# A change to a kernel

A Trainium2 kernel in raw Bass. Each change is traced through the code before it is run; then its result is given, and at the end why.

## The inputs

From the reference program:

~~~python
D_MODEL = 1024
BATCH = 1
SEQ = 512
DEPTH = 2
N_MEM = 256
XA_HEADS = 4
XA_HD = D_MODEL // XA_HEADS
W_A = D_MODEL
H_A = 8
HD_A = W_A // H_A
CONV_A = 4
C_RG = 8.0
W_B = D_MODEL // 2
POOL_WINDOWS = (2, 4, 8, 16)
G_B = len(POOL_WINDOWS)
HD_B = W_B // G_B
IN_AB = 2 * W_A + W_B
OUT_AB = W_A + W_B
CONV_C = 31
D_FF = 3 * D_MODEL
CONV_F = 3
EPS = 1e-6
N_EVEN = (DEPTH + 1) // 2
N_ODD = DEPTH // 2
DEPTH_2 = 1
GRID_W = 64
HEAD_DIM = 64
RWKV_HEADS = 8
RWKV_WIDTH = RWKV_HEADS * HEAD_DIM
DECAY_RANK = 64
ICLR_RANK = 64
GATE_RANK = 128
NA_HEADS = 8
NA_WIDTH = NA_HEADS * HEAD_DIM
NA_MAX_WIN_ROWS = 8
NA_WIN_COLS = 16
N_GROUPS = 4
EXPERTS_PER_GROUP = 8
N_EXPERTS = N_GROUPS * EXPERTS_PER_GROUP
D_EXPERT = 256
TOP_K_IN_GROUP = 2
RMS_EPS = 1e-6
GN_EPS = 64e-5
NEG_INF = -1e30
RWKV_COLS = 3 * RWKV_WIDTH + 2 * DECAY_RANK + 2 * ICLR_RANK + GATE_RANK
NA_COLS = 3 * NA_WIDTH
GATE_COLS = 2 * D_MODEL
IN_COLS = RWKV_COLS + NA_COLS + GATE_COLS
def setup_inputs(seed=0):
    out = dict(first_inputs(seed))
    for name, value in second_inputs(seed + 1).items():
        if name != "x":
            out[name + "_2"] = value
    return out
def setup_inputs(seed=0):
    import zlib
    import numpy as np
    out = dict(_drawn_inputs(seed))
    spreads = {}
    factors = {'a_gate_x_b': 4.694,
     'a_gate_a_b': 8.0,
     'c_b_pw1': 3.386,
     'c_ln_b': 3.149,
     'xa_norm': 4.07,
     'xa_mem_norm': 2.908,
     'lnx_g_2': 2.937,
     'lnx_b_2': 6.447,
     'q_gain_2': 8.0,
     'k_gain_2': 8.0,
     'rpb_2': 7.654,
     'b_gate_2': 8.0,
     'b_router_group_2': 46.943,
     'b_router_expert_2': 3.135}
    for name, (base, spread) in spreads.items():
        noise = np.random.default_rng([zlib.crc32(name.encode()), seed]).standard_normal(out[name].shape)
        drawn = base * np.exp(spread * noise) if base else spread * noise
        out[name] = __import__('jax').numpy.asarray(drawn.astype(out[name].dtype))
    for name, factor in factors.items():
        out[name] = (out[name] * factor).astype(out[name].dtype)
    return out
~~~

## The kernel

This version passes the check below. Parts that the changes do not touch are left out, as marked.

~~~python
import itertools
import math
from contextlib import ExitStack
import numpy as np
import concourse.bass as bass
from concourse import mybir
F32 = mybir.dt.float32
F32R = mybir.dt.float32r
U8 = mybir.dt.uint8
U32 = mybir.dt.uint32
ALU = mybir.AluOpType
ACT = mybir.ActivationFunctionType
AX_X = mybir.AxisListType.X
P = 128
D = 1024
S = 512
# ... lines 17 to 28 left out
HEAD = 64
# ... lines 30 to 42 left out
LEVELS = 6
QUARTER = 32
C_GROUPS = 5
# ... lines 46 to 64 left out
    at, n = {}, 0
    for key, _, _ in _vector_names():
        at[key] = n
# ... lines 68 to 70 left out
        at[key] = n
        n += taps * width // P
    for key in ("q_gain", "k_gain"):
        at[key] = n
# ... lines 75 to 137 left out
def _conv_taps(w):
    p = np.arange(P)
    rows = np.zeros((P, KT, 4, C_GROUPS), np.float32)
# ... lines 141 to 144 left out
    same = (p[:, None] % QUARTER == np.arange(QUARTER)[None, :]).astype(np.float32)
# ... lines 146 to 155 left out
    at, n = {}, 0
    for k, v in arrays.items():
        at[k] = (n, v.shape[1])
        n += v.shape[1]
    return at, n
class Line:
    counting = True
    def __init__(self, sem, step=1):
        self.sem, self.step, self.count, self.value = sem, step, 0, {}
    def mark(self, *event):
        self.count += self.step
        assert self.value.get(event, self.count) == self.count, event
        self.value[event] = self.count
        return self.sem, self.step
    def at(self, *event):
        return self.sem, (self.value.get(event, self.step) if Line.counting else self.value[event])
# ... lines 172 to 174 left out
    def matmul(self, *args, **kw):
        return self
# ... lines 177 to 179 left out
    def then_inc(self, *args):
        return self
    def wait_ge(self, *args):
        return self
def build(nc, stream, vectors, consts, rconsts, x_in, mem_in, gates_w, group_w, lora_w,
# ... lines 185 to 187 left out
    def line(name, step=1):
        lines.append(Line(stack.enter_context(nc.semaphore(name)), step))
# ... lines 190 to 193 left out
    def sb(ctx, name, shape, dt=F32):
        one = ctx.enter_context(nc.sbuf_tensor(name, shape, dt))
        over = math.prod(shape[1:]) * (1 if dt == U8 else 4) % 64
        if 0 < over <= 32:
            ctx.enter_context(nc.sbuf_tensor(f"fill{next(fill)}", [P, 8], F32))
# ... lines 199 to 209 left out
    bank = [stack.enter_context(nc.psum_tensor(f"bank{i}", [P, S], F32)) for i in range(8)]
# ... lines 211 to 289 left out
    PREP_STEPS, DIR_STEPS, TAIL_STEPS, NEXT_AT = 8, 22, 5, 15
# ... lines 291 to 295 left out
        p_gain8 = sb(ph, "p_gain8", [P, 1])
    first_half.close()
    with ExitStack() as ph:
        rc_at, n_rc = _places(_rwkv_consts())
# ... lines 300 to 308 stand in the diff
        na_score = sb(ph, "na_score", [P, 4, S])
        na_pT = sb(ph, "na_pT", [P, 4, S])
        rw_tail = sb(ph, "rw_tail", [P, 2, S])
        na_bias = sb(ph, "na_bias", [P, 2, 10, GRID_W])
        na_out = sb(ph, "na_out", [P, S])
        na_stat = sb(ph, "na_stat", [P, 4, 64])
        for d in range(2):
            of_direction(d, "GA")
        for d in range(2):
            of_direction(d, "X", "LT")
        rw_rkv12 = []
        for part in range(2):
            for i in range(SLOTS):
                place_of = (i - mixers_at) % SLOTS, part
                if place_of in ((0, 1), (1, 0)):
                    rw_rkv12.append(sb(ph, f"rw_rkv{len(rw_rkv12) + 1}", [P, 3, S]))
                    of_direction(len(rw_rkv12) - 1, "U")
                else:
                    for names in {(0, 0): ("XT2",), (1, 1): ("UW",), (2, 0): ("MT2",), (2, 1): ("N", "S")}[place_of]:
# ... lines 328 to 341 stand in the diff
        rw_tokV2 = sb(ph, "rw_tok_V", [P, 2, 4, P])
        rw_up = sb(ph, "rw_lora_w", [P, 3, RW])
        rw_rkv0 = sb(ph, "rw_rkv0", [P, 3, S])
        rw_c = sb(ph, "rw_constants", [P, n_rc])
        rw_masks = sb(ph, "rw_level_masks", [P, 2 * LEVELS, HEAD], U8)
        na_qk = sb(ph, "na_qk", [P, 2, S])
        rw_omka = sb(ph, "rw_omka", [P, 4])
        for d in range(2):
            of_direction(d, "DC")
# ... lines 351 to 426 left out
    def take_bank(T, name, freed_by, *event):
        b = bank_turn[0] % 7
        assert bank_of.get(name, b) == b, name
        bank_turn[0] += 1
        if bank_freed[b]:
            T.wait_ge(*bank_freed[b][0].at(*bank_freed[b][1]))
        bank_freed[b] = (freed_by, event)
        bank_of[name] = b
        return bank[b]
    def held(*name):
        return bank[bank_of[name]]
# ... lines 438 to 453 left out
    def act_split(A, m):
# ... lines 455 to 457 left out
        A.activation(ring(m)["hi"][m % SLOTS][:, :], ring(m)["raw"][m % RAW][:, :], ACT.Copy).then_inc(*w_hi.mark(m))
# ... lines 459 to 468 left out
    def matmul(T, out_ap, lhsT, rhs, first=True, last=True):
        return T.matmul(out_ap, lhsT, rhs, start=first, stop=last, skip_group_check=True)
# ... lines 471 to 474 left out
    def project(T, n, cols, c, acts, tiles, b, done, event, ready=None, width=S, rest=None):
# ... lines 476 to 487 left out
        return V.scalar_tensor_tensor(out=out_ap, in0=in0, scalar=scalar, in1=in1, op0=op0, op1=op1)
    def ts(V, out_ap, a, s1, s2, op0, op1=None):
# ... lines 490 to 498 left out
    def act_norm_tile(A, i, j, x_ready, xg_free=None, square_free=None):
# ... lines 500 to 554 left out
    def pe_norm_sums(T, i):
# ... lines 556 to 560 left out
        matmul(T, bank[7][:, :], const("ones"), square[:, (KT - 1) % 2, :], False, True).then_inc(
            *pe_norm.mark(i, "sum"))
    def act_norm_root(A, i):
        A.wait_ge(*pe_norm.at(i, "sum"))
        A.activation(root[:, :], bank[7][:, :], ACT.Sqrt, scale=1.0 / D, bias=const("eps")).then_inc(
# ... lines 566 to 571 left out
    def pe_out(T, units, cols, acts, tiles, done, tag, i=None, ready=None, opened=None, after=None):
# ... lines 573 to 584 left out
    def act_out(A, units, cols, added, tag, i, xg_free, square_free, beside=None, after=None, taken=0):
# ... lines 586 to 597 left out
    def dve_out(V, units, cols, done, added, tag, i=None, bias=None, beside=None, after=None, taken=0):
# ... lines 599 to 615 left out
        if i is not None and i not in (6, 8):
# ... lines 617 to 742 left out
    def act_decay(A):
        A.wait_ge(*dve_ab.at("s"))
        A.activation(decay_e, decay_s, ACT.Exp, scale=-1.0).then_inc(*act_ab.mark("decay_exp"))
    def act_mixer(A):
# ... lines 747 to 762 left out
        def grouped(*gs):
            for g in gs:
                A.wait_ge(*dve_ab.at("grouped", g))
                A.activation(ab_y_hi[:, 4 + g, :], ab_tmp[g % 2][:, :], ACT.Copy).then_inc(*act_ab.mark("yb_hi", g))
        def multipliers(mine):
# ... lines 768 to 770 left out
            for h in mine:
                A.activation(ab_mult[h], ab_ga[:, h % 4, :], ACT.Tanh, scale=decay_pos[:, h:h + 1]).then_inc(
                    *act_ab.mark("tanh", h))
                A.activation(ab_ga[:, h % 4, :], ab_ga[:, h % 4, :], ACT.Exp, scale=decay_neg[:, h:h + 1]).then_inc(
# ... lines 775 to 1056 left out
    def pe_xa_stage(T, l):
# ... lines 1058 to 1064 left out
        def values(u):
# ... lines 1066 to 1068 left out
            for t in range(2):
                b = take_bank(T, (l, "v", u, t), dve_xa, l, "v", u, t)
                rows = slice(t * P, (t + 1) * P)
# ... lines 1072 to 1296 left out
    def sp_conformer(Y):
        Y.wait_ge(*pe_f.at(0, "x", 2, KT - 1))
        Y.dma_start(c_mem[:, :, :], mem_in).then_inc(*c_mem_load.mark("mem"))
        Y.dma_start(c_rows[:, :], conv_taps).then_inc(*c_rows_load.mark("rows"))
# ... lines 1301 to 1312 left out
    def pe_conformer(T):
# ... lines 1314 to 1319 left out
        def mean(j):
            T.wait_ge(*dve_c.at("h", j))
            matmul(T, bank[7][:, :], const("ones"), c_h[:, j, :], j == 0, j == KT - 1).then_inc(*pe_c.mark("mean", j))
# ... lines 1323 to 1350 left out
    def act_conformer(A):
# ... lines 1352 to 1371 left out
        A.activation(c_mu[:, :], bank[7][:, :], ACT.Copy, scale=1.0 / D).then_inc(*act_c.mark("mean"))
# ... lines 1373 to 1381 left out
        for j in range(KT):
# ... lines 1383 to 1385 left out
            A.activation(c_s_hi[:, j, :], c_h[:, j, :], ACT.Copy).then_inc(*act_c.mark("s_hi", j))
        act_out(A, units_of("pw2", 4), 2 * P, dve_c, ("x",), 4, pe_c.at("c2", KT - 1), None)
    def dve_conformer(V):
# ... lines 1389 to 1393 left out
        def weights(j):
            if j >= 2:
                V.wait_ge(*pe_c.at("conv", j - 2))
            else:
                V.wait_ge(*c_rows_load.at("rows"))
# ... lines 1399 to 1534 left out
    def pe_second(T, first):
# ... lines 1536 to 1544 left out
        for u in range(2):
# ... lines 1546 to 1548 left out
            for t in range(4):
                rows = slice(t * P, (t + 1) * P)
# ... lines 1551 to 1565 left out
        for m in range(2 * KT):
# ... lines 1567 to 1571 left out
            if m == FIRST_AT:
                T.wait_ge(*rw_const_load.at("up"))
# ... lines 1574 to 1576 left out
    def act_second(A, first):
        A.wait_ge(*x_spilled[0].at("x"))
        for s, (name, u, c, mu) in enumerate(p_shifts):
# ... lines 1580 to 1584 left out
            A.activation(shift_target(s), p_shift[:, s % 2, :], ACT.Copy, scale=p_mu0[:, mu:mu + 1]).then_inc(
# ... lines 1586 to 1619 left out
    def dve_second(V, first):
# ... lines 1621 to 1625 left out
        ts(V, p_gain8[:, :], vcol("q_gain"), HEAD ** -0.5, None, ALU.mult).then_inc(*dve_p.mark("gain8"))
# ... lines 1627 to 1670 left out
        for m in range(2 * KT):
# ... lines 1672 to 1680 left out
            if m == FIRST_AT:
                V.wait_ge(*rw_const_load.at("up"))
                V.tensor_copy(rw_masks[:, :, :].rearrange("p m c -> p (m c)"), rw_masks_f32).then_inc(
# ... lines 1684 to 1697 left out
    def side_by_side(quarter, tail, attention, first):
        heads, others, running, begun, step = [attention()], [], [(0, first)], 1, PREP_STEPS
        while heads or others or running:
            if begun < 4 and step == begun * NEXT_AT:
# ... lines 1702 to 1709 left out
            if step * 7 % 10 < 7:
                advance(heads)
            step += 1
    def steps(n):
        for step in range(n):
            yield
    def rconst(name):
        a, n = rc_at[name]
# ... lines 1718 to 1723 stand in the diff
        return ap.unsqueeze(1).to_broadcast([P, n, HEAD])
    def blocks(b, n):
        return b[:, 0:n * HEAD].rearrange("p (n c) -> p n c", c=HEAD)
    def fours(q):
        return slice(4 * q, 4 * q + 4)
    def quad(b):
        return b[:, :].rearrange("p (t c) -> p t c", t=4)
    def by_chunk(ap):
        return ap.rearrange("p (c t) -> p c t", t=CHUNK)
    def even_odd(ap):
        return ap.rearrange("p (i e) j -> p e i j", e=2)
    rw_masks_f32 = x[:, 3:5, :].rearrange("p a b -> p (a b)")[:, 0:2 * LEVELS * HEAD]
# ... lines 1736 to 1743 left out
    def wait_stored(E):
        for i in range(P_GATE + 2 * KT - STAGES, P_GATE + 2 * KT):
            E.wait_ge(*p_store[i % STAGES].at(i))
# ... lines 1747 to 1755 left out
    def sp_before_combine(Y):
        for d in range(2):
            Y.wait_ge(*pe_rw[d].at("UW", 3, 1))
# ... lines 1759 to 1769 left out
    def sp_first(Y):
# ... lines 1771 to 1773 left out
        Y.dma_start(rw_up[:, :, :], lora_w).then_inc(*rw_const_load.mark("up"))
# ... lines 1775 to 1780 left out
    def sp_mixers(Y):
# ... lines 1782 to 1795 left out
        def attention():
# ... lines 1797 to 1800 left out
            for t in range(4):
# ... lines 1802 to 1805 left out
                for half in range(2):
# ... lines 1807 to 1809 left out
                    for a in range(2):
                        for par in range(2):
                            at = 1 - a + 4 * (1 - half)
                            Y.dma_start(na_bias[a * HEAD:(a + 1) * HEAD, par, :, :],
                                        bias_na[2 * t + par, at:at + 10, :, :].rearrange("m q k -> q m k")).then_inc(
# ... lines 1815 to 1828 left out
        for step in range(PREP_STEPS):
            advance(first)
        side_by_side(quarter, tail, attention, first)
    def pe_parts(T):
        def quarter(t):
            return [key(t)] + [direction(t, d) for d in range(2)]
        def head_sums(T, b, squares):
            for i in range(4):
                mm = matmul(T, b[:, 2 * i:2 * i + 2], squares[:, i * P:(i + 1) * P], const("head_ones")[:, 0:P:HEAD])
            return mm
        def spread(T, b, columns):
            for i in range(4):
                for e in range(2):
                    mm = matmul(T, b[half_rows(e), i * P:(i + 1) * P],
                                columns[:, 2 * i + e:2 * i + e + 1].to_broadcast([P, HEAD]), const("ident"))
# ... lines 1844 to 1857 left out
            b = take_bank(T, ("kk_inv", t), dve_kk, "kk", t)
            T.wait_ge(*dve_kk.at("inv", t))
            mm = spread(T, b, kk_inv)
            mm.then_inc(*pe_kk.mark("inv", t))
# ... lines 1862 to 1869 stand in the diff
                b = take_bank(T, (name, t, d), by_act, name, t)
                matmul(T, b[:, :], rw_up[half_rows(d), m, t * P:(t + 1) * P], low[half_rows(d), :]).then_inc(
                    *done.mark(name, t))
            yield from steps(PREP_STEPS - 1 - d)
            b = take_bank(T, ("At", t, d), by_act, "At", t, 1)
            T.wait_ge(*by_dve.at("A", t))
# ... lines 1876 to 1881 stand in the diff
                    for q in range(2):
                        for e in range(2):
                            rows, c = half_rows(q ^ e), half_rows(2 * i + e)
                            mm = matmul(T, b[q][half_rows(e ^ cross), i * HEAD:(i + 1) * HEAD], lhs[rows, c],
                                        rhs[rows, c])
                        if i == 3:
                            mm.then_inc(*done.mark(name, t, q))
            def block_product(b, n, e, out_half, lhs, rhs):
# ... lines 1890 to 1900 stand in the diff
            for q in range(2):
                T.wait_ge(*by_dve.at("lak", t, q))
            for par in range(2):
                for i in range(4):
                    for e in range(2):
                        mm = matmul(T, b[half_rows(e), (4 * par + i) * HEAD:(4 * par + i + 1) * HEAD],
                                    one["U"][half_rows(e), block_at(par, e, i), :],
                                    rw_tokV[half_rows(e), i, par * HEAD:(par + 1) * HEAD])
            mm.then_inc(*done.mark("G", t))
# ... lines 1910 to 1916 stand in the diff
                    for e in range(2):
# ... lines 1918 to 1927 stand in the diff
                    T.wait_ge(*pool_rw[d].at(name, t))
                    for i in range(4):
                        mm = T.transpose(b[:, i * P:(i + 1) * P], src[:, i * P:(i + 1) * P], const("ident"))
                    mm.then_inc(*done.mark(name, t))
                T.wait_ge(*by_act.at("U", t, l))
                if l < LEVELS - 1:
                    b_x = take_bank(T, ("X", t, d, l), by_dve, "X", t, l)
                b = take_bank(T, ("XT", t, d, l), by_dve, "XT", t, l)
                for n in range(8):
                    for e in range(2):
                        if l < LEVELS - 1:
                            mx = block_product(b_x, n, e, 1 - e, XT, one["U"])
                        mm = block_product(b, n, e, e, one["U"], XT)
                if l < LEVELS - 1:
                    mx.then_inc(*done.mark("X", t, l))
                mm.then_inc(*done.mark("XT", t, l))
                yield
            T.wait_ge(*by_dve.at("XT", t, LEVELS - 1))
            T.wait_ge(*by_act.at("G", t))
            for par in range(2):
                b = take_bank(T, ("UW", t, d, par), by_act, "UW", t, par)
                for i in range(4):
                    for e in range(2):
                        mm = matmul(T, b[half_rows(e), i * P:(i + 1) * P], XT[half_rows(e), block_at(par, e, i), :],
                                    one["GA"][half_rows(e), par, i, :])
# ... lines 1953 to 1969 stand in the diff
                T.wait_ge(*(act_tail.at("y", t - 1) if t else act_norm.at(7, "root")))
            def y_within(q):
                T.wait_ge(*by_dve.at("Lrk", t, q))
# ... lines 1973 to 1991 stand in the diff
                b = take_bank(T, ("S", t, d, step), by_dve, "S", t, step)
                c = order[step]
                T.wait_ge(*by_dve.at("S", t, step - 1))
                for par in range(2):
# ... lines 1996 to 2003 stand in the diff
                for par in range(2):
                    hc = slice(par * HEAD, (par + 1) * HEAD)
                    o = slice(c * CHUNK, (c + 1) * CHUNK)
                    mm = matmul(T, bank[7][hc, o], one["S"][hc, c, :], R[hc, o], False, d == 1 and c == 7)
# ... lines 2008 to 2030 left out
        def attention():
            for u in range(8):
# ... lines 2033 to 2037 left out
                for i in na_order:
                    qt, hc = 2 * half + i % 2, half_rows(i // 2)
                    b = take_bank(T, ("na_s", u, i), dve_na, "score", u, i)
                    matmul(T, b[:, :], na_qk[hc, 0, qt * P:(qt + 1) * P], na_qk[hc, 1, :]).then_inc(
# ... lines 2042 to 2058 left out
                for k in range(4):
                    T.wait_ge(*act_na.at("pT", u, k))
                    for par in range(2):
                        hc = half_rows(par)
# ... lines 2063 to 2066 left out
    def act_parts(A):
        def quarter(t):
            return [key(t)] + [direction(t, d) for d in range(2)]
        def act_identities(t, d):
            one, done = rw[d], act_rw[d]
            A.activation(one["X"][:, :, :], repeated(rconst("ident2"), 8), ACT.Copy).then_inc(*done.mark("X", t))
            if t >= 2:
                A.wait_ge(*pe_rw[d].at("UW", t - 2, 1))
            A.activation(one["XT2"][:, t % 2], repeated(rconst("ident2"), 8), ACT.Copy).then_inc(*done.mark("XT", t))
        def key(t):
# ... lines 2077 to 2086 left out
            A.activation(rw_tokV2[:, t % 2], quad(held("tokV", t)), ACT.Copy).then_inc(*act_kk.mark("tokV", t))
        def direction(t, d):
            done, by_pe, by_dve = act_rw[d], pe_rw[d], dve_rw[d]
            one = rw[d]
# ... lines 2091 to 2093 left out
            dR, dA, dH = (t2, t3, t0) if d == 0 else (t1, t0, t3)
            A.wait_ge(*by_pe.at("lw", t))
            if t:
                A.wait_ge(*pool_rw[d].at("tokB", t - 1))
            A.activation(t0, held("lw", t, d)[:, :], ACT.Sigmoid, bias=vcol(w0, t)).then_inc(*done.mark("lw", t))
            A.wait_ge(*by_pe.at("a", t))
            A.activation(t1, held("a", t, d)[:, :], ACT.Sigmoid, bias=vcol(a0, t)).then_inc(*done.mark("a", t))
            yield from steps(3)
            if t:
                A.wait_ge(*pe_rw[d].at("U", t - 1, LEVELS - 1))
                act_identities(t, d)
            yield
            A.wait_ge(*by_dve.at("cumulative", t))
# ... lines 2107 to 2118 stand in the diff
            yield from steps(PREP_STEPS - 6 - d)
            if t == 0:
                A.wait_ge(*pe_p.at("logit", 2 * KT - 1))
                act_identities(t, d)
            A.wait_ge(*by_pe.at("At", t))
            if t:
                A.wait_ge(*by_pe.at("UW", t - 1, 1))
            for par in range(2):
# ... lines 2127 to 2135 stand in the diff
            A.activation(one["GA"][:, :, :, 0:HEAD], held("G", t, d)[:, :].rearrange("p (a t c) -> p a t c", a=2, t=4),
                         ACT.Copy).then_inc(*done.mark("G", t))
            for l in range(1, LEVELS):
                A.wait_ge(*by_pe.at("U", t, l))
                A.activation(one["U"][:, :, :], blocks(held("U", t, d, l), 8), ACT.Copy).then_inc(*done.mark("U", t, l))
                yield
                if l == 3 or l == 4:
                    name = ("tokB", "tokK")[l - 3]
                    A.wait_ge(*by_pe.at(name, t))
                    if t:
# ... lines 2146 to 2152 stand in the diff
                if t:
                    A.wait_ge(*by_pe.at("y", t - 1))
                A.activation(one["UW"][:, par, :, :], quad(held("UW", t, d, par)), ACT.Copy).then_inc(
                    *done.mark("UW", t, par))
            yield
            for step in range(8):
                yield
        def tail(t):
# ... lines 2161 to 2166 left out
            A.activation(rw_tail[:, 0, :], bank[7][:, :], ACT.Copy).then_inc(*act_tail.mark("y", t))
# ... lines 2168 to 2172 left out
            A.activation(tail_root, held("tail_var", t)[:, 0:8], ACT.Sqrt, scale=1.0 / HEAD,
                         bias=const("gn_eps")).then_inc(*act_tail.mark("root", t))
            if t == 3:
                A.wait_ge(*y_reload[0].at("y"))
                for k in range(3):
                    A.activation(mix_y_hi[:, k, :], y_tile(0, k), ACT.Copy).then_inc(*act_mix.mark("y_hi", 0, k))
            for step in range(TAIL_STEPS - 2):
                yield
        def attention():
            for u in range(8):
# ... lines 2183 to 2194 left out
                for k in range(4):
                    A.wait_ge(*pe_na.at("t", u, k))
                    A.activation(na_pT[:, k, :], held("na_t", u, k)[:, :], ACT.Copy).then_inc(
# ... lines 2198 to 2204 left out
                A.activation(na_out[:, 2 * P * half:2 * P * (half + 1)], held("na_o", u)[:, 0:2 * P], ACT.Copy).then_inc(
# ... lines 2206 to 2211 left out
    def dve_parts(V):
        def quarter(t):
            return [key(t)] + [direction(t, d) for d in range(2)]
        def key(t):
            V.wait_ge(*rkv_load[t % 3][1].at(t))
            ts(V, rw_kk[:, :], rkv_of(t)[1], vcol("k_k", t), None, ALU.mult).then_inc(*dve_kk.mark("k", t))
            for step in range(2):
# ... lines 2219 to 2222 left out
            V.wait_ge(*pe_kk.at("inv", t))
            V.tensor_tensor(rw_kk[:, :], rw_kk[:, :], held("kk_inv", t)[:, :], ALU.mult).then_inc(
                *dve_kk.mark("kk", t))
        def direction(t, d):
            done, by_pe, by_act = dve_rw[d], pe_rw[d], act_rw[d]
# ... lines 2228 to 2235 stand in the diff
            up, low = up_low[d]
            yield from steps(2 + d)
            V.wait_ge(*by_act.at("lw", t))
            ts(V, t0, t0, -float(np.exp(-0.5)), None, ALU.mult).then_inc(*done.mark("lw", t))
            V.wait_ge(*done.now())
            V.tensor_tensor_scan(t2, rconst("reset"), t0, 0.0, ALU.mult, ALU.add).then_inc(*done.mark("cumulative", t))
            yield
            V.wait_ge(*by_act.at("a", t))
            if t:
                V.wait_ge(*by_pe.at("tokK", t - 1))
                V.wait_ge(*pool_rw[d].at("tokB", t - 1))
            ts(V, Kh, t1, vcol("k_a", t), rw_omka[:, t:t + 1], ALU.mult, ALU.add).then_inc(*done.mark("kd0", t))
            V.wait_ge(*done.now())
            V.tensor_tensor(Kh, Kh, k_, ALU.mult).then_inc(*done.mark("kd", t))
            V.wait_ge(*done.at("cumulative", t))
            V.tensor_tensor(t3, t2, t0, ALU.subtract).then_inc(*done.mark("before", t))
            yield
            V.wait_ge(*dve_kk.at("kk", t))
            V.tensor_tensor(Bh, kk, t1, ALU.mult).then_inc(*done.mark("kka", t))
# ... lines 2255 to 2264 left out
            V.wait_ge(*by_act.at("R", t))
            V.tensor_tensor(R, R, r_, ALU.mult).then_inc(*done.mark("R", t))
            V.wait_ge(*by_act.at("A", t))
            stt(V, A_, A_, -1.0, kk, ALU.mult, ALU.mult).then_inc(*done.mark("A", t))
            yield
            V.wait_ge(*by_act.at("B", t))
            V.tensor_tensor(K, B, Kh, ALU.mult).then_inc(*done.mark("K", t))
# ... lines 2272 to 2303 stand in the diff
                                      blocks(held("X", t, d, l), 8)).then_inc(*done.mark("X", t, l))
                V.wait_ge(*by_pe.at("XT", t, l))
                V.copy_predicated(XT[:, :, :], repeated(rw_masks[:, 2 * l + up, :], 8),
                                  blocks(held("XT", t, d, l), 8)).then_inc(*done.mark("XT", t, l))
                yield
            yield
# ... lines 2310 to 2323 stand in the diff
            V.memset(St[:, order[0], :], 0.0).then_inc(*done.mark("S", t, -1))
            for step in range(7):
                yield
                c, c_next = order[step], order[step + 1]
                V.wait_ge(*by_pe.at("S", t, step))
                if step == 0:
                    V.wait_ge(*done.at("N", t, 1))
                V.tensor_tensor(St[:, c_next, :], held("S", t, d, step)[:, 0:HEAD], N_[:, c, :], ALU.add).then_inc(
                    *done.mark("S", t, step))
            yield
        def tail(t):
# ... lines 2335 to 2342 left out
            stt(V, yt, held("tail_sum", t)[:, :], -1.0 / HEAD, yt, ALU.mult, ALU.add).then_inc(
# ... lines 2344 to 2364 left out
        def attention():
            for u in range(8):
                yield
                for i in na_order:
                    st = na_stat[:, i, 0:4]
                    at = 2 - 2 * (i % 2)
                    rows = na_bias[:, i // 2, at:at + 8, :].rearrange("p m k -> p (m k)")
# ... lines 2372 to 2376 left out
                    V.tensor_tensor(na_score[:, i, :], held("na_s", u, i)[:, :], rows, ALU.add).then_inc(
# ... lines 2378 to 2394 left out
    def pool_parts(G):
        def quarter(t):
            return [direction(t, d) for d in range(2)]
        def pool_decays(t, d):
# ... lines 2399 to 2402 left out
            G.tensor_tensor(one["MT2"][:, t % 2], rconst("ident2").unsqueeze(1).to_broadcast([P, 8, HEAD]),
                            one["DC"][:, :].unsqueeze(2).to_broadcast([P, 8, HEAD]), ALU.mult).then_inc(
                *pool_rw[d].mark("MT", t))
        def direction(t, d):
            done, by_act, by_dve = pool_rw[d], act_rw[d], dve_rw[d]
            one = rw[d]
            Bh, Kh, ksum = one["Bh"][:, :], one["Kh"][:, :], rw_ksum[:, t % 2, :]
            dH = rw_temps[d][0 if d == 0 else 3]
            yield from steps(3 + d)
            G.wait_ge(*by_dve.at("kd", t))
            if t >= 2:
                G.wait_ge(*dve_tail.at("scaled", t - 2))
            if d == 1:
                G.wait_ge(*dve_rw[0].at("kd", t))
                G.tensor_tensor(ksum, rw[0]["Kh"][:, :], Kh, ALU.add).then_inc(*done.mark("ksum", t))
# ... lines 2418 to 2422 left out
            G.wait_ge(*by_act.at("H", t))
            G.wait_ge(*by_dve.at("K", t))
            if d == 0:
                G.wait_ge(*pool_rw[1].at("ksum", t))
            G.tensor_tensor(Kh, Kh, dH, ALU.mult).then_inc(*done.mark("tokK", t))
            G.wait_ge(*by_dve.at("B", t))
            G.tensor_tensor(Bh, Bh, dH, ALU.mult).then_inc(*done.mark("tokB", t))
# ... lines 2430 to 2453 left out
    def pe_combine(T):
# ... lines 2455 to 2469 left out
        for k in range(KT):
            if k == 2:
                T.wait_ge(*act_norm.at(8, "square", KT - 1))
                matmul(T, bank[7][:, :], const("ones"), square[:, (KT - 1) % 2, :], False, True).then_inc(
# ... lines 2474 to 2485 left out
    def act_combine(A):
        for side, name in enumerate(("o_rwkv", "o_na")):
# ... lines 2488 to 2492 left out
            for k in range(0 if side else 3, 4):
                A.activation(mix_y_hi[:, k, :], y_tile(side, k), ACT.Copy).then_inc(*act_mix.mark("y_hi", side, k))
            for half in range(2):
                if (side, half) != (0, 0):
                    act_take(A, place[(name, half)])
                if side:
                    for j in range(4 * half, 4 * half + 4):
                        A.wait_ge(*dve_mix.at("sum", j))
                        A.activation(mix_z_hi[:, j, :], mix_gate[:, j % 4, :], ACT.Copy).then_inc(
# ... lines 2502 to 2591 left out
        row = (3 * e + u) * P
# ... lines 2593 to 2599 left out
    def sp_experts(Y):
# ... lines 2601 to 2607 left out
        for t in range(4):
            Y.dma_start(h_rows[t * P:(t + 1) * P, :], row_of(t, slice(0, D))).then_inc(*h_store.mark(t))
# ... lines 2610 to 2632 left out
    def pe_rows_of_tile(T, j):
# ... lines 2634 to 2637 left out
        mm.then_inc(*pe_e.mark("rows", j))
# ... lines 2639 to 2721 left out
    def act_h_tile(A, j):
        if j >= 4:
            A.wait_ge(*pe_e.at("rows", j - 2))
# ... lines 2725 to 2727 left out
    def act_rows_of_tile(A, j):
        A.wait_ge(*pe_e.at("rows", j))
# ... lines 2730 to 2733 left out
    def act_turn_rows(A, k):
# ... lines 2735 to 2737 left out
        A.activation(e_h_turned[:, k % 2, 0:4, :], held("turn", k, 0)[:, :].rearrange("p (k c) -> p k c", k=4),
                     ACT.Copy).then_inc(*act_e.mark("h_turned", k, 0))
    def act_experts(A):
# ... lines 2741 to 2747 left out
        A.activation(r_g_tmp, r_g_tmp, ACT.Exp).then_inc(*act_e.mark("g_exp"))
        A.activation(r_w2, r_w2, ACT.Exp).then_inc(*act_e.mark("w2_exp"))
        A.wait_ge(*h_store.at(3))
        act_turn_rows(A, 0)
        for k in range(PAIRS + 1):
# ... lines 2753 to 2760 left out
            if k >= 1:
# ... lines 2762 to 2764 left out
                A.activation(e_y_row[:, (k - 1) % 2, 0:S], held("down", k - 1, 0)[:, :], ACT.Copy).then_inc(
# ... lines 2766 to 2819 left out
        for c, one in enumerate((r_one1, r_one2)):
# ... lines 2821 to 2824 left out
        V.tensor_tensor(r_both.rearrange("p e t -> p t e"), r_choice[0], r_choice[1], ALU.add).then_inc(*dve_e.mark("both"))
# ... lines 2826 to 2901 left out
            V.tensor_tensor(e_w_index[:, :, u], r_owner, econst("row")[:, u:u + 1].to_broadcast([P, SPARE]),
                            ALU.add).then_inc(*dve_e.mark("w_index", u))
# ... lines 2904 to 3053 left out
        for step in range(PREP_STEPS):
# ... lines 3055 to 3071 left out
        for one in lines:
# ... lines 3073 to 3084 left out
def _unit_arrays(inp):
# ... lines 3086 to 3099 left out
    for l in range(DEPTH):
        for m in "kvqo":
            w[f"w{m}{l}"] = pack(inp[f"xa_w{m}"][l], 2 * P)
        up = inp["f_w_up"][l]
# ... lines 3104 to 3182 left out
~~~

## The check

Each version is built for the chip and then run in the instruction-level simulator with its race detector on. The run must end, and the outputs must be finite and agree with the reference within bounds. A version can fail by a data race, a semaphore race, a deadlock, NaN or inf, wrong values, a read of memory that it has not written, or a refusal by the build. The simulator fills memory that was never written with NaN and refuses most reads of bytes that still belong to an earlier tile.

## Change 1, to the kernel above

~~~diff
--- before.py
+++ after.py
@@ -300,9 +300,9 @@
         rw = [{}, {}]
         def of_direction(d, *names):
             for m in names:
-                shape = {"R2": [P, 2, S], "MT2": [P, 2, 8, HEAD], "XT2": [P, 2, 8, HEAD], "tokB": [P, 4, P],
+                shape = {"AR": [P, 3, S], "TB": [P, 16, HEAD], "MT2": [P, 2, 8, HEAD], "XT2": [P, 2, 8, HEAD],
                          "tokK": [P, 4, P], "GA": [P, 2, 4, P], "UW": [P, 2, 4, P], "DC": [P, 8]}.get(m, None)
-                if m in ("A", "B", "K", "Bh", "Kh"):
+                if m in ("B", "K", "Bh", "Kh"):
                     shape = [P, S]
                 rw[d][m] = sb(ph, f"rw_{m}{d}", shape or [P, 8, HEAD])
         na_v = sb(ph, "na_v", [P, 2, 4, P])
@@ -328,14 +328,14 @@
                         for d in range(2):
                             of_direction(d, names)
         for d in range(2):
-            of_direction(d, "tokB", "tokK")
+            of_direction(d, "TB", "tokK")
         for d in range(2):
-            of_direction(d, "Lrb", "Lrk")
+            of_direction(d, "Lrk")
         rw_gap = sb(ph, "rw_gap", [P, 264])
         for d in range(2):
-            of_direction(d, "A", "B", "K", "Bh", "Kh")
+            of_direction(d, "B", "K", "Bh", "Kh")
         for d in range(2):
-            of_direction(d, "R2")
+            of_direction(d, "AR")
         rw_key = sb(ph, "rw_key", [P, 2, S])
         rw_kk = sb(ph, "rw_kk", [P, S])
         rw_ksum = sb(ph, "rw_ksum", [P, 2, S])
@@ -1718,6 +1718,20 @@
         return rw_c[:, a:a + n]
     def block_at(par, e, i):
         return 4 * (par ^ e) + i
+    def r_of(d, t):
+        return rw[d]["AR"][:, 2 * (t % 2), :]
+    def a_of(d):
+        return rw[d]["AR"][:, 1, :]
+    def ar_of(d, t):
+        return rw[d]["AR"][:, t % 2:t % 2 + 2, :]
+    def tok_b(d):
+        return rw[d]["TB"][:, 0:8, :].rearrange("p (i a) c -> p i (a c)", a=2)
+    def low_rb(d):
+        return rw[d]["TB"][:, 8:16, :]
+    def two_of(b, rows, i):
+        return b[rows, i * P:(i + 1) * P].rearrange("p (w c) -> p w c", w=2)
+    def part_of(b, w):
+        return b[:, :].rearrange("p (i w c) -> p w i c", w=2, c=HEAD)[:, w]
     def half_rows(e):
         return slice(e * CHUNK, (e + 1) * CHUNK)
     def repeated(ap, n):
@@ -1862,8 +1876,8 @@
         def direction(t, d):
             done, by_act, by_dve = pe_rw[d], act_rw[d], dve_rw[d]
             one, rw_tokV = rw[d], rw_tokV2[:, t % 2]
-            R, MT = one["R2"][:, t % 2, :], one["MT2"][:, t % 2]
-            A_, B, K, Bh, Kh = [one[m][:, :] for m in ("A", "B", "K", "Bh", "Kh")]
+            R, A_, AR, MT = r_of(d, t), a_of(d), ar_of(d, t), one["MT2"][:, t % 2]
+            B, K, Bh, Kh = [one[m][:, :] for m in ("B", "K", "Bh", "Kh")]
             XT = one["XT2"][:, t % 2]
             yield from steps(1 + d)
             for m, (name, low) in enumerate((("lw", wl), ("a", al))):
@@ -1876,6 +1890,15 @@
             for i in range(4):
                 mm = T.transpose(b[:, i * P:(i + 1) * P], A_[:, i * P:(i + 1) * P], const("ident"))
             mm.then_inc(*done.mark("At", t))
+            def pair_products(name, lhs, freed):
+                b = [take_bank(T, (name, t, d, q), by_dve, freed, t, q) for q in range(2)]
+                for i in range(4):
+                    for q in range(2):
+                        for e in range(2):
+                            rows, c = half_rows(q ^ e), half_rows(2 * i + e)
+                            mm = matmul(T, two_of(b[q], half_rows(e), i), lhs[rows, c], AR[rows, :, c])
+                        if i == 3:
+                            mm.then_inc(*done.mark(name, t, q))
             def products(name, lhs, rhs, freed_by, freed, cross=0):
                 b = [take_bank(T, (name, t, d, q), freed_by, freed, t, q) for q in range(2)]
                 for i in range(4):
@@ -1890,11 +1913,11 @@
                 return matmul(T, b[half_rows(out_half), n * HEAD:(n + 1) * HEAD], lhs[half_rows(e), n, :],
                               rhs[half_rows(e), n, :])
             T.wait_ge(*by_dve.at("B", t))
+            pair_products("BA", B, "Lrb")
             products("AB", A_, B, by_dve, "X0", 1)
-            products("BL", B, A_, by_act, "LT", 1)
-            products("BA", B, A_, by_dve, "XT0")
-            yield
-            products("KA", K, A_, by_dve, "lak")
+            yield
+            T.wait_ge(*by_dve.at("K", t))
+            pair_products("KA", K, "Lrk")
             yield
             b = take_bank(T, ("G", t, d), by_act, "G", t)
             T.wait_ge(*act_kk.at("tokV", t))
@@ -1910,7 +1933,7 @@
             for l in range(1, LEVELS):
                 b = take_bank(T, ("U", t, d, l), by_act, "U", t, l)
                 if l == 1:
-                    T.wait_ge(*by_act.at("LT", t, 1))
+                    T.wait_ge(*by_act.at("LT", t, 1, 1))
                 else:
                     T.wait_ge(*by_dve.at("XT", t, l - 1))
                 for n in range(8):
@@ -1918,10 +1941,6 @@
                         mm = block_product(b, n, 1 - e, e, one["LT"], one["X"])
                 mm.then_inc(*done.mark("U", t, l))
                 yield
-                if l == 1:
-                    products("BR", B, R, by_dve, "Lrb")
-                if l == 2:
-                    products("KR", K, R, by_dve, "Lrk")
                 if l == 3 or l == 4:
                     name, src = (("tokB", Bh), ("tokK", Kh))[l - 3]
                     b = take_bank(T, (name, t, d), by_act, name, t)
@@ -1953,17 +1972,21 @@
                 mm.then_inc(*done.mark("UW", t, par))
             yield
             T.wait_ge(*by_act.at("UW", t, 1))
-            b_eo = [take_bank(T, ("MN", t, d, e), by_dve, "N", t, e) for e in range(2)]
-            UW, tokB, tokK = one["UW"], one["tokB"], one["tokK"]
+            b_mz = [take_bank(T, ("MZ", t, d, e), by_dve, "Z", t, e) for e in range(2)]
+            b_n = [take_bank(T, ("N", t, d, e), by_dve, "N", t, e) for e in range(2)]
+            UW, TB, tokB, tokK = one["UW"], one["TB"], tok_b(d), one["tokK"]
+            for q in range(2):
+                T.wait_ge(*by_dve.at("Lrb", t, q))
             corners = [(par, e, half_rows(par), half_rows(e)) for par in range(2) for e in range(2)]
             for i in range(4):
-                o, o2 = slice(i * HEAD, (i + 1) * HEAD), slice((4 + i) * HEAD, (5 + i) * HEAD)
+                o = slice(i * HEAD, (i + 1) * HEAD)
                 for par, e, hc, rows in corners:
-                    matmul(T, b_eo[e][hc, o], UW[rows, par, i, HEAD:P], tokB[rows, i, hc])
+                    at, n = 2 * i + par, 8 + block_at(par, e, i)
+                    matmul(T, two_of(b_mz[e], hc, i), UW[rows, par, i, HEAD:P], TB[rows, at:n + 1:n - at, :])
                 for par, e, hc, rows in corners:
-                    matmul(T, b_eo[e][hc, o2], tokB[rows, i, hc], UW[rows, par, i, 0:HEAD], True, False)
+                    matmul(T, b_n[e][hc, o], tokB[rows, i, hc], UW[rows, par, i, 0:HEAD], True, False)
                 for par, e, hc, rows in corners:
-                    mm = matmul(T, b_eo[e][hc, o2], tokK[rows, i, hc], rw_tokV[rows, i, hc], False, True)
+                    mm = matmul(T, b_n[e][hc, o], tokK[rows, i, hc], rw_tokV[rows, i, hc], False, True)
             mm.then_inc(*done.mark("MN", t))
             opened = d == 1
             if not opened:
@@ -1973,19 +1996,12 @@
                 for i in range(4):
                     at = [(q ^ e, half_rows(q ^ e), half_rows(e), half_rows(2 * i + e)) for e in range(2)]
                     for par, hc, rows, o in at:
-                        matmul(T, bank[7][hc, o], UW[rows, par, i, 0:HEAD], one["Lrb"][rows, 4 * q + i, :],
+                        matmul(T, bank[7][hc, o], UW[rows, par, i, 0:HEAD], TB[rows, 8 + 4 * q + i, :],
                                not opened and q == 0 and i == 0, False)
                     for par, hc, rows, o in at:
-                        matmul(T, bank[7][hc, o], rw_tokV[rows, i, hc], one["Lrk"][rows, 4 * q + i, :], False, False)
+                        mm = matmul(T, bank[7][hc, o], rw_tokV[rows, i, hc], one["Lrk"][rows, 4 * q + i, :], False, False)
+                return mm
             y_within(0)
-            b_z = [take_bank(T, ("Z", t, d, e), by_dve, "Z", t, e) for e in range(2)]
-            for i in range(4):
-                for q in range(2):
-                    for e in range(2):
-                        par, n = q ^ e, 4 * q + i
-                        mm = matmul(T, b_z[e][half_rows(par), i * HEAD:(i + 1) * HEAD], UW[half_rows(e), par, i, HEAD:P],
-                                    one["Lrb"][half_rows(e), n, :])
-            mm.then_inc(*done.mark("Z", t))
             order = chunk_order[d]
             for step in range(7):
                 yield
@@ -1996,8 +2012,8 @@
                     hc = slice(par * HEAD, (par + 1) * HEAD)
                     mm = matmul(T, b[hc, 0:HEAD], MT[hc, c, :], one["S"][hc, c, :])
                 mm.then_inc(*done.mark("S", t, step))
-                if step == 1:
-                    y_within(1)
+                if step == 0:
+                    y_within(1).then_inc(*done.mark("within", t))
             yield
             T.wait_ge(*by_dve.at("S", t, 6))
             for c in range(8):
@@ -2107,12 +2123,12 @@
             A.wait_ge(*by_dve.at("rest", t))
             if t:
                 A.wait_ge(*pool_rw[d].at("MT", t - 1))
-                A.wait_ge(*by_pe.at("KR", t - 1, 1))
+                A.wait_ge(*by_pe.at("KA", t - 1, 1))
             if t >= 2:
                 A.wait_ge(*by_pe.at("y", t - 2))
             A.activation(one["DC"][:, :], by_chunk(t2)[:, :, CHUNK - 1], ACT.Exp).then_inc(*done.mark("DC", t))
-            A.activation(one["R2"][:, t % 2, :], dR, ACT.Exp).then_inc(*done.mark("R", t))
-            A.activation(one["A"][:, :], dA, ACT.Exp).then_inc(*done.mark("A", t))
+            A.activation(r_of(d, t), dR, ACT.Exp).then_inc(*done.mark("R", t))
+            A.activation(a_of(d), dA, ACT.Exp).then_inc(*done.mark("A", t))
             A.activation(one["B"][:, :], dR, ACT.Exp, scale=-1.0).then_inc(*done.mark("B", t))
             yield
             A.activation(dH, dH, ACT.Exp).then_inc(*done.mark("H", t))
@@ -2127,9 +2143,11 @@
                 A.activation(one["GA"][:, par, :, HEAD:P], quad(held("At", t, d))[:, :, par * HEAD:(par + 1) * HEAD],
                              ACT.Copy).then_inc(*done.mark("At", t, par))
             for q in range(2):
-                A.wait_ge(*by_pe.at("BL", t, q))
-                A.activation(one["LT"][:, fours(q), :], blocks(held("BL", t, d, q), 4), ACT.Copy).then_inc(
-                    *done.mark("LT", t, q))
+                A.wait_ge(*by_dve.at("XT0", t, q))
+                for e in range(2):
+                    A.activation(one["LT"][half_rows(1 - e), fours(q), :],
+                                 part_of(held("BA", t, d, q), (t + 1) % 2)[half_rows(e)], ACT.Copy).then_inc(
+                        *done.mark("LT", t, q, e))
             yield
             yield
             A.wait_ge(*by_pe.at("G", t))
@@ -2146,7 +2164,8 @@
                         A.wait_ge(*by_pe.at("MN", t - 1))
                     else:
                         wait_stored(A)
-                    A.activation(one[name][:, :, :], quad(held(name, t, d)), ACT.Copy).then_inc(*done.mark(name, t))
+                    A.activation(tok_b(d) if l == 3 else one["tokK"][:, :, :], quad(held(name, t, d)), ACT.Copy).then_inc(
+                        *done.mark(name, t))
                 yield
             for par in range(2):
                 A.wait_ge(*by_pe.at("UW", t, par))
@@ -2228,8 +2247,8 @@
             one = rw[d]
             r_, k_, v_ = rkv_of(t)
             kk = rw_kk[:, :]
-            R, MT = one["R2"][:, t % 2, :], one["MT2"][:, t % 2]
-            A_, B, K, Bh, Kh = [one[m][:, :] for m in ("A", "B", "K", "Bh", "Kh")]
+            R, A_, MT = r_of(d, t), a_of(d), one["MT2"][:, t % 2]
+            B, K, Bh, Kh = [one[m][:, :] for m in ("B", "K", "Bh", "Kh")]
             N_, St = one["N"], one["S"]
             XT = one["XT2"][:, t % 2]
             t0, t1, t2, t3 = rw_temps[d]
@@ -2272,32 +2291,33 @@
             V.tensor_tensor(B, B, Bh, ALU.mult).then_inc(*done.mark("B", t))
             yield from steps(PREP_STEPS - 6 - d)
             for q in range(2):
+                V.wait_ge(*by_pe.at("BA", t, q))
+                V.wait_ge(*by_act.at("XT", t))
+                V.copy_predicated(XT[:, fours(q), :], repeated(rw_masks[:, up, :], 4),
+                                  part_of(held("BA", t, d, q), (t + 1) % 2)).then_inc(*done.mark("XT0", t, q))
+            for q in range(2):
                 V.wait_ge(*by_pe.at("AB", t, q))
-                V.wait_ge(*by_act.at("XT", t))
                 V.copy_predicated(one["X"][:, fours(q), :], repeated(rw_masks[:, low, :], 4),
                                   blocks(held("AB", t, d, q), 4)).then_inc(*done.mark("X0", t, q))
+            if t == 0:
+                wait_stored(V)
+            else:
+                V.wait_ge(*by_pe.at("within", t - 1))
+            V.wait_ge(*by_act.at("LT", t, 1, 1))
             for q in range(2):
-                V.wait_ge(*by_pe.at("BA", t, q))
-                V.copy_predicated(XT[:, fours(q), :], repeated(rw_masks[:, up, :], 4),
-                                  blocks(held("BA", t, d, q), 4)).then_inc(*done.mark("XT0", t, q))
+                V.tensor_tensor(low_rb(d)[:, fours(q), :], part_of(held("BA", t, d, q), t % 2),
+                                repeated(rconst(f"incl{up}"), 4), ALU.mult).then_inc(*done.mark("Lrb", t, q))
             yield
             for q in range(2):
                 V.wait_ge(*by_pe.at("KA", t, q))
-                V.tensor_tensor(one["U"][:, fours(q), :], blocks(held("KA", t, d, q), 4),
+                V.tensor_tensor(one["U"][:, fours(q), :], part_of(held("KA", t, d, q), (t + 1) % 2),
                                 repeated(rconst(f"strict{up}"), 4), ALU.mult).then_inc(*done.mark("lak", t, q))
+            for q in range(2):
+                V.tensor_tensor(one["Lrk"][:, fours(q), :], part_of(held("KA", t, d, q), t % 2),
+                                repeated(rconst(f"incl{up}"), 4), ALU.mult).then_inc(*done.mark("Lrk", t, q))
             yield
             for l in range(1, LEVELS):
                 yield
-                if l == 1 or l == 2:
-                    name, product = (("Lrb", "BR"), ("Lrk", "KR"))[l - 1]
-                    if t == 0:
-                        wait_stored(V)
-                    for q in range(2):
-                        V.wait_ge(*by_pe.at(product, t, q))
-                        if t:
-                            V.wait_ge(*by_pe.at("S", t - 1, 2))
-                        V.tensor_tensor(one[name][:, fours(q), :], blocks(held(product, t, d, q), 4),
-                                        repeated(rconst(f"incl{up}"), 4), ALU.mult).then_inc(*done.mark(name, t, q))
                 if l < LEVELS - 1:
                     V.wait_ge(*by_pe.at("X", t, l))
                     V.copy_predicated(one["X"][:, :, :], repeated(rw_masks[:, 2 * l + low, :], 8),
@@ -2310,14 +2330,12 @@
             V.wait_ge(*by_pe.at("MN", t))
             V.wait_ge(*pool_rw[d].at("MT", t))
             for e in range(2):
-                mn = held("MN", t, d, e)[:, :].rearrange("p (m c j) -> p m c j", m=2, c=4)
-                V.tensor_tensor(even_odd(MT[:, :, :])[:, e], even_odd(MT[:, :, :])[:, e], mn[:, 0], ALU.add).then_inc(
-                    *done.mark("MT", t, e))
-                V.tensor_copy(even_odd(N_[:, :, :])[:, e], mn[:, 1]).then_inc(*done.mark("N", t, e))
-            V.wait_ge(*by_pe.at("Z", t))
+                V.tensor_tensor(even_odd(MT[:, :, :])[:, e], even_odd(MT[:, :, :])[:, e],
+                                part_of(held("MZ", t, d, e), 0), ALU.add).then_inc(*done.mark("MT", t, e))
+                V.tensor_copy(even_odd(N_[:, :, :])[:, e], blocks(held("N", t, d, e), 4)).then_inc(*done.mark("N", t, e))
             for e in range(2):
                 chunks = R.rearrange("p (i e c) -> p e i c", e=2, c=CHUNK)[:, e]
-                V.tensor_tensor(chunks, chunks, blocks(held("Z", t, d, e), 4), ALU.add).then_inc(*done.mark("Z", t, e))
+                V.tensor_tensor(chunks, chunks, part_of(held("MZ", t, d, e), 1), ALU.add).then_inc(*done.mark("Z", t, e))
             order = chunk_order[d]
             if t:
                 V.wait_ge(*by_pe.at("y", t - 1))
~~~

### Trace

1. Hunks in order.
- 300: new `AR` [P,3,S], `TB` [P,16,HEAD]; `A`, `R2`, `tokB`, `Lrb` go.
- 328: allocation names follow.
- 1718: views `r_of`, `a_of`, `ar_of`, `tok_b`, `low_rb`, `two_of`, `part_of`.
- 1862, 2107, 2228: R and A_ become slices of `AR`; ACT's wait on "KR" becomes "KA".
- 1876, 1890: `pair_products` for "BA" (freed by "Lrb") and "KA" (freed by "Lrk"); "BL" removed; wait on "K" added.
- 1910: PE waits ("LT", t, 1, 1).
- 1918: products "BR", "KR" removed.
- 1953: banks "MZ" and "N" replace "MN"; stepped operand of `TB`.
- 1973, 1996: "Z" matmuls removed; `y_within(1)` moves to step 0 and marks "within".
- 2127: ACT copies LT from the "BA" banks.
- 2146: tokB goes to `tok_b(d)`.
- 2272: DVE reads "BA" for XT0 and Lrb, "KA" for lak and Lrk; old block removed.
- 2310: DVE reads "MZ", "N".

2. Sizes. `AR` is 3×512 fp32 = `A` + `R2`; `TB` is 16×64 = `tokB` (4×128) + `Lrb` (8×64). The first group held tokB0, tokK0, tokB1, tokK1, Lrb0, Lrk0, Lrb1, Lrk1: 16 KiB; it now holds 2×(4+2)+2×2 = 16 KiB up to `rw_gap`. B, K, Bh, Kh move down by the removed `A`; what lay under those bytes in the earlier phase is in lines left out.

3. AR indices. t=0: R is slot 0, A slot 1, `ar_of` is 0:2 = [R, A]. t=1 and t=3: R is slot 2, `ar_of` is 1:3 = [A, R]. So A's w is (t+1)%2 (1, 0, 1, 0) and R's w is t%2. XT0, LT and lak use `(t + 1) % 2`; Lrb and Lrk use `t % 2`. All five selections agree with the old products BA, KA, BR, KR.

4. `pair_products` shapes. lhs [64, 64], rhs `AR[rows, :, c]` [64, 2, 64], output `two_of` [64, 2, 64] at columns i×128 to i×128+127; i=3 ends at 512, one bank. Rows come from `q ^ e`: for one bank q, e=0 and e=1 use different row halves and write different output halves, hence different quadrants. The skill's PSUM page ties the TensorE collision to different row tiles in one bank × quadrant, and these are disjoint. Are both slots written before the read? PE waits "B"; DVE marks "R", "A", "K", "B" in that order on one counter, so the value at "B" includes them, and the added wait on "K" is already met.

5. LT values. Old "BL" had cross=1: the product for e landed in `half_rows(e ^ 1)`, and was B^T·A as in "BA". Now ACT reads `half_rows(e)` of the bank and writes `half_rows(1 - e)` of LT: input [64,4,64] starting at partition 0 or 64, output at the other. Each operand takes its partitions from its own dim 0, and the values equal the old layout. A builder rule on unequal starts for ACT: the Trainium skill does not say, and this stays a small open risk.

6. "BA" bank readers: DVE XT0, ACT LT, DVE Lrb. ACT waits `by_dve.at("XT0", t, q)`; DVE waits ("LT", t, 1, 1), the last of four marks, before Lrb. For q=0, ACT reads bank 0 of the pair while DVE may read bank 1: different banks. The release event "Lrb" is the last reader. LT's overwrite against U matmuls of t-1 is closed by `A.wait_ge(*pe_rw[d].at("U", t - 1, LEVELS - 1))`.

7. Deadlock in that chain? PE takes BA (2 banks), then AB (2) in one step. DVE: XT0, X0, wait LT, Lrb. ACT: At copies, wait XT0, LT. XT0 needs ("XT", t), marked by `act_identities` before the At copies. At most At, BA, AB: 5 banks per direction step, so no take within the step wraps onto its own bank out of 7. The yields: PE BA/AB, yield, KA, yield; DVE and ACT keep the same two yields. In the MN step 4 banks are taken (before: 2 + 2), freed by DVE in its matching step after "MN". All engines step through `side_by_side` alike, so each wait points to the same or an earlier step; no cycle forms.

8. Waits removed with the Lrb/Lrk block: `wait_stored(V)`, the product waits and ("S", t-1, 2). `wait_stored` returns before Lrb at t=0, and Lrk follows later in DVE's stream. For t≥1 `by_pe.at("within", t - 1)` replaces the S wait: it is attached to the last matmul of `y_within(1)`, and the skill's TensorE page states matmuls complete in program order, so the MZ and both `y_within` reads of Lrb and Lrk are done. Is "within" early enough? With PREP_STEPS 8, NEXT_AT 15: quarter t+1 reaches BA at its local step about 8, which is local 23 of quarter t, past DIR steps where S step 0 stands (8 + 2 + 10 + 3 ≈ 23). The old wait, ("S", t-1, 2) at local 8+3 and later, stood two steps after S step 0 and three steps after BA. So the old margin shrinks by about one step: old wait at b+3 for event s+2, new wait at b for event s. Counting PE yields from BA=b: KA b+1, G and U1 b+2, each level two steps, XT5 at b+11, UW b+12, MN b+13, S0 b+14. The next BA is at b+15 > b+14, which closes it.

9. ACT's wait moved to ("KA", t-1, 1). The last reader of A, B at t-1 is now KA (AB precedes it), so the overwrite of slot 1 and of B is ordered; K's DVE overwrite waits `by_act.at("B", t)`, after that. R of t-2 is closed by ("y", t-2). The Z update of R by DVE follows "MN", later than KA's read.

10. Stepped operand. at = 2i+par, n = 8+4(par^e)+i. i=0, par=0, e=0: 0:9:8 gives blocks 0, 8. i=3, par=1, e=0: 7:16:8 gives 7, 15. i=3, par=1, e=1: at 7, n 11, step 4. Steps are positive and inside 16. Block 2i+par is `tokB[:, i, par half]`; block n is Lrb index 4q+i with q = par^e, as the old Z used. w=0 feeds MT, w=1 feeds R. In `b_mz[e]` all writes use row half e.

11. Writers of TB before MZ. tokB: ACT's copy precedes "UW" marks, and PE waits ("UW", t, 1). Lrb: new waits on ("Lrb", t, q). tokB overwrite waits ("MN", t-1).

12. `b_n` groups. For each i, start on (par, e) clears bank e on half par; the tokK matmul follows before the next start there. Finished groups keep their data. Removed wait on "Z": the MZ data is covered by "MN", the last matmul. PE's S step waits ("S", t, -1), marked after "MT" and "Z". `b_n` is freed by "N", `b_mz` by "Z", each the last read.

13. `y_within(1)` at step 0 waits "Lrk" (t,1), long marked; flags are unchanged, and bank 7's order stays within-0, within-1, final.

14. Weighing. No certain fault is found. The riskiest new accesses are the three-way read of the "BA" banks, closed by the XT0 and ("LT", t, 1, 1) waits, and the Lrb/Lrk overwrite, closed by "within". Residual risks are the shifted B/K placement and the cross-half ACT copy. The forecast is a pass.

Verdict before the run: it passes the check (chance of passing: 70 in 100).

### Result

The version failed with a data race.

~~~text
PsumBankConflict: PSUM bank conflict (core 0): PE WRITE(bank7) and the earlier PE WRITE(bank7) both use PSUM bank 7, partitions 64-95, and nothing orders them: the earlier instruction is PE instruction #8683 and engine PE is only synchronized with PE instructions through #8603. PSUM collision: two Tensor Engine matmuls from different row tiles (stationary operands at SBUF partitions 64 and 0, tiling mode 64x64) write the same PSUM bank quadrant (partitions 64-127 and 64-127) without ordering. The PE array runs different row tiles of one tiling mode concurrently; on trn2 this is NRT error 1004 (PSUM_COLLISION) at 4 or more fp32 columns per matmul and silently wrong sums at 1-2 columns.
Prior Instruction I-9923 :  PE Matmult out=[dt.float32@bank7_set+33216:[[512, 64], [1, 64]]] in=[dt.float32@rw_Lrk1_set+32960:[[512, 64], [1, 64]], dt.float32@rw_tok_V_set+65984:[[1024, 64], [1, 64]]] start_tensor_calc=False stop_tensor_calc=False tile_size=(64, 64) tile_position=(64, 64) 
Current Instruction I-9929 :  PE Matmult wait:S[dve_rwkv0]>=21 out=[dt.float32@bank7_set+32768:[[512, 64], [1, 64]]] in=[dt.float32@rw_TB0_set+768:[[1024, 64], [1, 64]], dt.float32@rw_UW0_set+512:[[1024, 64], [1, 64]]] start_tensor_calc=False stop_tensor_calc=False tile_size=(64, 64) tile_position=(0, 64) 
~~~

## Trying a fix

The message sets two bank 7 writes against each other. The earlier one reads `rw_Lrk1` and `rw_tok_V` at partition 64: the last matmul of direction 1's `y_within(0)`, rows 64-127 into partitions 64-127. The current one reads `rw_TB0` and `rw_UW0` at partition 0: the first matmul of direction 0's `y_within(1)`, where `q ^ e` crosses the halves. The change moved it to `if step == 0:`. At old step 1, PE had waited for DVE's ("S", t, 0), which follows PE's first S product and so both directions' `y_within(0)`. At step 0 it has only ("S", t, -1), which follows "MN". If the row tiles and the bank quadrants stay as they are, a repair must supply PE's completion of `y_within(0)`. Waiting on PE's own ("S", t, 0) does so and keeps "within" early, as the Lrb overwrite needs.

~~~diff
--- before.py
+++ after.py
@@ -2014,4 +2014,5 @@
                 mm.then_inc(*done.mark("S", t, step))
                 if step == 0:
+                    T.wait_ge(*done.at("S", t, 0))
                     y_within(1).then_inc(*done.mark("within", t))
             yield
~~~

The S product of step 0 is issued after `y_within(0)` of both directions, and matmuls complete in order, so its count closes the crossing of row tiles. Direction 1 waits likewise; its crossed tiles match direction 0's. PE waits for an increment it has already issued, so no cycle and no new count arise. The run stopped in an early quarter, so a deadlock or race in later quarters, over banks or the Lrb overwrite, may still be hidden. Chance of passing: 77 in 100.

The patched version passed the check.

The check passes, and the patch cures the fault: PE itself waits until the S product of step 0 has completed. The code that advances the two directions in turn is left out; the message shows their order for the reported pair. It was not run on a chip. The first text's "as the Lrb overwrite needs" says too much: DVE's `V.wait_ge(*by_pe.at("within", t - 1))` orders that overwrite at whichever step PE sets the mark. Whether a later mark could close a cycle of waits rests on left-out lines.

## Why change 1 failed

The Trainium skill (PSUM — Partial Sum Buffer) gives the rule: different row tiles may not write one quadrant of one bank at the same time, and software has to synchronise them. Queue order on PE is not that synchronisation. Before the change, the S recurrence supplied it through DVE, one step later.

A chip is exposed too: at 64 columns an overlap raises error 1004. Whether these two overlap in time was not run.

The trace in hindsight. Step 13 went wrong: "flags are unchanged, and bank 7's order stays within-0, within-1, final." It took issue order on PE as enough and looked at one direction only. Step 4 had stated the row-tile rule, but step 13 did not apply it to `bank[7]`.

Step 12 closed the removed "Z" wait for data only. That mark stood after the direction's own `y_within(0)`, so its removal also dropped an ordering, though it never covered the reported pair, whose earlier write belongs to direction 1.

The closing count of step 8 holds: S step 0 is at b+14, local step 22, and its first estimate of about 23 is one too high. Step 9 misnamed the last reader of B: "KA" reads K and `AR`, and B is last read by "AB". The ordering it claimed still holds, since "AB" is issued before "KA".

Step 14 carried the error of step 13 into its forecast and did not list `bank[7]` among the risks.

To carry over. When a matmul group that writes a shared PSUM bank is moved, or a wait in front of it goes, list the row tile and output quadrant of each earlier writer, those of interleaved streams included. Where the row tile differs on one quadrant in one tiling mode, find between the two writes an explicit PE drain, or a PE wait that leads back to a PE mark set by that writer or by a matmul issued after it.
